# A change to a kernel

A Trainium2 kernel in raw Bass. Each change is traced through the code before it is run; then its result is given, and at the end why.

## The inputs

From the reference program:

~~~python
D_MODEL = 1024
BATCH = 1
SEQ = 512
DEPTH = 2
DEC_BATCH = 8
DEC_SEQ = 1
PAST_LEN = 1024
PAGE_SIZE = 128
HEAD_DIM = 64
ROT_DIM = HEAD_DIM // 4
ROPE_THETA = 500000.0
ATTN_SCALE = HEAD_DIM ** -0.5
A_HEADS = 12
A_KV_HEADS = 4
IDX_HEADS = 8
IDX_DIM = 64
IDX_SCALE = (IDX_HEADS * IDX_DIM) ** -0.5
TOPK_MAX = 256
B_GROUPS = ((128, 1), (512, 4), (2048, 16))
B_HEADS = 4
MEM_LEN = 256
MEM_HEADS = 4
D_FF = 2816
EPS = 1e-6
Q_BLOCK = 128
N_A = (DEPTH + 1) // 2
N_B = DEPTH // 2
A_IN = (A_HEADS + 2 * A_KV_HEADS + MEM_HEADS) * HEAD_DIM + IDX_HEADS * IDX_DIM + IDX_DIM + IDX_HEADS
A_OUT = (A_HEADS + MEM_HEADS) * HEAD_DIM
B_IN = (len(B_GROUPS) * 3 * B_HEADS + MEM_HEADS) * HEAD_DIM
B_OUT = (B_HEADS + MEM_HEADS) * HEAD_DIM
kernel_name = 'dsa_dilated_hybrid_decoder_step'
~~~

The reference program's inputs, by name, type and shape:

~~~text
x_prompt: float32 [1, 512, 1024]
x_sample: float32 [8, 1, 1024]
cache_kv_a: float32 [1, 80, 128, 2, 4, 64]
cache_kidx_a: float32 [1, 80, 128, 64]
state_kv_b1: float32 [1, 8, 128, 2, 4, 64]
state_kv_b2: float32 [1, 8, 512, 2, 4, 64]
state_kv_b3: float32 [1, 8, 1024, 2, 4, 64]
cache_mem_kv: float32 [2, 8, 256, 2, 4, 64]
page_table: int32 [8, 8]
mem_prompt: float32 [1, 256, 1024]
ffn_norm: float32 [2, 2, 1024]
w_ffn_in: float32 [2, 2, 1024, 5632]
w_ffn_out: float32 [2, 2, 2816, 1024]
mix_norm: float32 [2, 1024]
mem_norm: float32 [2, 1024]
w_mem_kv: float32 [2, 1024, 512]
w_in_a: float32 [1, 1024, 2120]
w_out_a: float32 [1, 1024, 1024]
w_in_b: float32 [1, 1024, 2560]
w_out_b: float32 [1, 512, 1024]
final_norm: float32 [1024]
~~~

## The kernel

This version passes the check below. Parts that the changes do not touch are left out, as marked.

~~~python
from contextlib import ExitStack
import concourse.bass as bass
from concourse import mybir
F32 = mybir.dt.float32
F32R = mybir.dt.float32r
I32 = mybir.dt.int32
ALU = mybir.AluOpType
ACT = mybir.ActivationFunctionType
AX_X = mybir.AxisListType.X
P = 128
D = 1024
KT = D // P
SEQ, NSAMP = 512, 8
T = SEQ + NSAMP
TH = T // 2
NBLK = SEQ // P
# ... lines 17 to 19 left out
HD = 64
MEM = 256
PAST, PAGE = 1024, 128
NPAGE = PAST // PAGE
TOPK_PROMPT, TOPK_SAMPLE = 128, 256
SCALE = HD ** -0.5
IDX_SCALE = float((8 * 64) ** -0.5)
EPS = 1e-6
NEG = -1e30
TAKEN = -3e38
# ... lines 30 to 32 left out
ROWS_A, ROWS_4 = NSAMP * 12, NSAMP * 4
PAIRS_A = [(0, 3), (1, 4), (2, 5), (6, 9), (7, 10), (8, 11)]
# ... lines 35 to 47 left out
def ring_plan():
    items, loads, last = [], [0] * SLOTS, [None] * SLOTS
    for what, kind, layer in (("key", "idx", 0), ("key", "mem", 0), ("key", "a", 0), ("value", "mem", 0),
# ... lines 51 to 53 left out
        for first in range(0, NSAMP, per):
            r = len(items)
            slot = r if kind == "idx" else (r - 2) % SLOTS
            dmas = per * NPAGE if kind in ("idx", "a") else 1
            loads[slot] += 16 * dmas
            items.append(dict(what=what, kind=kind, layer=layer, first=first, r=r, slot=slot, loaded=loads[slot],
# ... lines 60 to 79 stand in the diff
        def sb(name, shape, dt=F32):
            return ctx.enter_context(nc.sbuf_tensor(name, shape, dt))
        def sem(name):
            return ctx.enter_context(nc.semaphore(name))
        arena_at = (nc.sbuf_base + 31) // 32 * 32
        arena = sb("arena", [P, (2 * KT + 24) * T + 4 * CH])
        def placed(name, shape, dt, at):
            return nc.alloc_sbuf_tensor_at(name, shape, dt, offset=arena_at + 4 * at)
        y = sb("y", [P, KT, T])
        X_AT, ACT_AT, W_AT = 0, 2 * KT * T, (2 * KT + 24) * T
# ... lines 90 to 96 left out
        tg = sb("tg", [P, 2, T])
        tu = sb("tu", [P, 2, T])
# ... lines 99 to 102 left out
        memk = sb("memk", [P, 2, 2, MEM])
        memv = sb("memv", [P, 2, 2, MEM])
        gains = sb("gains", [P, 9, KT])
        cosf = sb("cosf", [P, T])
        sinf = sb("sinf", [P, T])
        rot = sb("rot", [P, P])
        ident = sb("ident", [P, P])
# ... lines 110 to 116 stand in the diff
        iws = sb("iws", [64, 8])
        scs = sb("scs", [P, COLS_A])
        work = sb("work", [P, COLS_A])
        tkw = sb("tkw", [P, 768])
        qblk = sb("qblk", [P, 2 * ROWS_A * NSAMP])
        ring = sb("ring", [P, 2, CH])
        ring_w = placed("ring_w", [P, 4, CH], F32, W_AT)
# ... lines 124 to 128 left out
        VALUES_AT = ACT_AT + 16 * T
        a_tiles = [tiles[:, i, :] for i in range(16)]
        a_v = placed("a_v", [P, NBLK, 256], F32, VALUES_AT)
        a_vs = placed("a_vs", [8, 256], F32, VALUES_AT + 3584)
        a_maskb = placed("a_maskb", [P, 1152], F32, VALUES_AT + 1280)
        a_sc = placed("a_sc", [P, 1152], F32, VALUES_AT + 2432)
        b_tiles = a_tiles[:14]
# ... lines 136 to 146 stand in the diff
        OUT_AT = [96, 0]
        ot = placed("ot", [P, KT, T], F32, X_AT + KT * T)
        mraw = placed("mraw", [P, KT, MEM], F32, ACT_AT)
        mh = [placed("mh0", [P, KT, MEM], F32R, ACT_AT + 2048),
              placed("mh1", [P, KT, MEM], F32R, ACT_AT + 8720)]
        ml = [placed("ml0", [P, KT, MEM], F32R, ACT_AT + 4096),
              placed("ml1", [P, KT, MEM], F32R, ACT_AT + 6144)]
# ... lines 154 to 157 left out
        ps = ctx.enter_context(nc.psum_tensor("ps", [P, 8, 512], F32))
        psf = ps[:, :, :].rearrange("p b c -> p (b c)")
# ... lines 160 to 163 left out
        const_loaded = sem("const_loaded"); rope_loaded = sem("rope_loaded")
        y_loaded = sem("y_loaded"); mem_loaded = sem("mem_loaded")
        pages_loaded = sem("pages_loaded"); ones_set = sem("ones_set")
        w_loaded = [sem("w_loaded0"), sem("w_loaded1")]
        w_head = sem("w_head"); w_rest = sem("w_rest"); w_used = sem("w_used")
        x_head = sem("x_head"); x_rest = sem("x_rest"); sq_ready = sem("sq_ready"); ssum_done = sem("ssum_done")
        rms_ready = sem("rms_ready"); rms_read = sem("rms_read"); tok_read = sem("tok_read")
        rstd_ready = sem("rstd_ready"); rtok_ready = sem("rtok_ready")
        gate_ready = sem("gate_ready"); up_ready = sem("up_ready")
        silu_ready = sem("silu_ready"); hid_ready = sem("hid_ready")
        act_head = sem("act_head"); act_rest = sem("act_rest"); y_added = sem("y_added")
        m_head = sem("m_head"); m_rest = sem("m_rest"); m_sq = sem("m_sq"); m_sum = sem("m_sum")
        m_rms = sem("m_rms"); m_sqrt = sem("m_sqrt"); m_rstd = sem("m_rstd"); m_first = sem("m_first")
        mkv_done = sem("mkv_done")
        t_ready = sem("t_ready"); raw_ready = sem("raw_ready"); rot_ready = sem("rot_ready")
        sin_ready = sem("sin_ready"); cos_ready = sem("cos_ready"); roped = sem("roped")
        v_ready = sem("v_ready"); v_done = sem("v_done"); out_first = sem("out_first")
        iw_ready = sem("iw_ready"); iw_done = sem("iw_done")
        ix_ready = sem("ix_ready"); ix_relu = sem("ix_relu"); ix_added = sem("ix_added")
        chain_done = sem("chain_done"); mask_ready = sem("mask_ready")
        six_relu = sem("six_relu"); six_sum = sem("six_sum"); six_done = sem("six_done")
        q_zeroed = sem("q_zeroed"); q_placed = sem("q_placed")
        r_loaded = [sem(f"r_loaded{i}") for i in range(SLOTS)]
        r_used = sem("r_used")
# ... lines 188 to 193 stand in the diff
        new_ready = sem("new_ready"); new_copied = sem("new_copied"); rowo_ready = sem("rowo_ready"); rowo_stored = sem("rowo_stored")
# ... lines 195 to 215 stand in the diff
        mixers = [
            dict(layer=0, norm=1, chunk=plan["in_a"], out_chunk=plan["out_a"], ntiles=16, tile0=0, rope0=0,
                 roped=A_ROPED, tiles=a_tiles, v0=0, v_units=[(0, tb) for tb in range(5)], acc=16, out_kt=8, ot0=0,
                 out0=0, mem_q=14),
            dict(layer=1, norm=4, chunk=plan["in_b"], out_chunk=plan["out_b"], ntiles=14, tile0=16, rope0=13,
                 roped=list(range(12)), tiles=b_tiles, v0=5, v_units=[(g, tb) for g in range(3) for tb in range(5)],
# ... lines 222 to 226 left out
        SEARCH_STEPS = 2 * (3 * (TOPK_PROMPT // 8 + 1) + TOPK_SAMPLE // 8 + 1)
# ... lines 228 to 269 left out
        def load_pages(eng, it):
            src = "kpool" if it["what"] == "key" else "vpool"
# ... lines 272 to 277 left out
        def _(sp):
# ... lines 279 to 292 left out
            def load_loop(n0, src, first, count, cols):
                with sp.Fori(0, count // 2) as i:
                    for b in range(2):
                        sp.wait_ge(w_head, 2 * i + (n0 + b - 1))
                        sp.wait_ge(w_rest, 2 * i + (n0 + b - 1))
# ... lines 298 to 312 left out
            def ring_loads(kind, what, layer):
                for it in items:
                    if (it["kind"], it["what"], it["layer"]) != (kind, what, layer) or it["r"] in BY_SCALAR:
                        continue
                    if it["after"] is not None:
                        sp.wait_ge(r_used, it["after"] + 1)
                    if it["slot"] >= 2:
                        sp.wait_ge(w_used, mixers[layer]["out_chunk"])
                    if kind == "a":
                        load_pages(sp, it)
                    else:
                        src = ins[f"{kind}_{what}"] if kind == "b" else ins[f"mem_{what}"][layer]
# ... lines 325 to 335 left out
            sp.wait_ge(pages_loaded, 16)
# ... lines 337 to 350 left out
            for i in range(2):
                load(plan["out_b"] + i, ins["w_out_b"][i])
            for r in range(2):
# ... lines 354 to 362 stand in the diff
            ffn_loads(3)
            for m in range(KT):
                sp.wait_ge(fin_ready, m + 1)
                sp.dma_start(outs["y"][:, m, :], y[:, m, :]).then_inc(out_written, 16)
            sp.wait_ge(out_written, 16 * (2 + 4 + 3 + KT))
            sp.wait_ge(copied, 16 * 3 * NSAMP)
        @block.tensor
        def _(pe):
# ... lines 371 to 519 left out
            def values_in(M):
# ... lines 521 to 529 left out
                    product([ps[0:rows, 2 * (i % 3), 0:256]], lambda kt: xh[:, kt, tokens(tb, g)],
                            lambda kt: xl[:, kt, tokens(tb, g)], lambda kt: [wh[:, n % 2, kt * 256:(kt + 1) * 256]],
                            lambda kt: [wl[:, n % 2, kt * 256:(kt + 1) * 256]], KT).then_inc(done, 1)
# ... lines 533 to 595 stand in the diff
                for tb in range(NBLK):
                    mm = pe.transpose(ps[:, 4, tb * 8:tb * 8 + 8], a_tiles[5][0:8, tb * P:(tb + 1) * P], ident[0:8, 0:8])
                mm = pe.matmul(ps[0:64, 5, 0:8], e8, a_tiles[5][0:8, SEQ:T], start=True, stop=True)
                mm.then_inc(iw_ready, 1)
                k = 0
                for blk in range(1, NBLK):
                    for h in range(8):
# ... lines 603 to 605 left out
                        pe.matmul(ps[:, k % 4, 0:(blk + 1) * P], a_tiles[h // 2][rows, blk * P:(blk + 1) * P],
                                  a_tiles[4][rows, 0:(blk + 1) * P], start=True, stop=True).then_inc(ix_ready, 1)
# ... lines 608 to 625 left out
            def row_scores(k):
# ... lines 627 to 631 left out
                for it in [it for it in its if it["what"] == "key"]:
                    pe.wait_ge(r_loaded[it["slot"]], it["loaded"])
                    for b in range(it["first"], it["first"] + per):
                        keys = slot(it["slot"])[:, (b - it["first"]) * kw:(b - it["first"] + 1) * kw]
# ... lines 636 to 738 left out
            A, B = mixers
            pe.wait_ge(rope_loaded, 16 * 4)
            tiles_in(A, 0, 6)
# ... lines 742 to 756 stand in the diff
            pe.wait_ge(y_added, 80)
            rms(6, 0)
        @block.scalar
        def _(act):
            def split(n, i=None):
# ... lines 762 to 765 left out
                act.activation(wh[:, n % 2, :], raw[:, n % 2, :], ACT.Copy).then_inc(w_head, 1)
# ... lines 767 to 774 left out
            def prepare(norm, m, acc=None, i=None, last=False):
# ... lines 776 to 782 left out
                act.activation(tu[:, m % 2, :], tile, ACT.Square).then_inc(sq_ready, 1)
                if not last:
                    gain = gains[:, norm, m:m + 1] if i is None else gains[:, norm, bass.ds(at, 1)]
                    to = xh[:, m, :] if i is None else xh[:, bass.ds(at, 1), :].rearrange("p a t -> p (a t)")
                    act.activation(to, tile, ACT.Identity, scale=gain).then_inc(x_head, 1)
            def root(norm, bank, tok_bank=None):
# ... lines 789 to 791 left out
                if tok_bank is not None:
                    for r, cols in ((P, slice(0, 4)), (NSAMP, slice(4, 5)), (P, slice(5, 9))):
                        a = act.activation(rtok[0:r, cols], ps[0:r, tok_bank, cols], ACT.Sqrt, bias=epsb[0:r, 0:1],
                                           scale=1.0 / D)
                    a.then_inc(tok_read, 1)
            def memory_keys_values():
                def heads(layer):
                    for kt in range(KT):
                        act.activation(mh[layer][:, kt, :], mraw[:, kt, :], ACT.Identity,
                                       scale=gains[:, 7 + layer, kt:kt + 1]).then_inc(m_head, 1)
# ... lines 802 to 809 left out
                act.activation(mrstd[:, :], ps[:, 6, 0:MEM], ACT.Sqrt, bias=epsb[:, 0:1], scale=1.0 / D).then_inc(m_sqrt, 1)
                act.activation(mrtok[:, :], ps[:, 7, 0:2], ACT.Sqrt, bias=epsb[:, 0:1], scale=1.0 / D).then_inc(m_sqrt, 1)
# ... lines 812 to 823 left out
            def ffn(f):
                n, g, acc, norm = plan[f"ffn{f}"], FT * f, FFN_ACC[f], FFN_NORM[f]
                for h in range(2):
                    count = HALF_TILES[h]
                    def in_tile(b, i):
                        act.wait_ge(gate_ready, 2 * i + (g + b + 1))
                        act.activation(tg[:, b, :], tg[:, b, :], ACT.Silu).then_inc(silu_ready, 1)
                        act.wait_ge(hid_ready, 2 * i + (g + b + 1))
                        act.activation(acth[:, bass.ds(2 * i + b, 1), :].rearrange("p a t -> p (a t)"), tg[:, b, :],
                                       ACT.Copy).then_inc(act_head, 1)
# ... lines 834 to 865 left out
            def values_in(M):
                for i, (g, tb) in enumerate(M["v_units"]):
# ... lines 868 to 870 left out
                    rows, col = NSAMP if tb == 4 else P, rtok_col(tb, g)
# ... lines 872 to 879 left out
                if M["layer"] == 0:
                    stores = ((outs["kidx"], a_tiles[4][0:64, :]), (outs["k_a"], tiles[:, 12:14, :]),
# ... lines 882 to 884 left out
                              (outs["vs_b"], b_vs[:, :, :]))
                for to, src in stores:
# ... lines 887 to 919 stand in the diff
                   .then_inc(iw_done, 1)
                k = 0
                for blk in range(1, NBLK):
                    for h in range(8):
# ... lines 924 to 926 left out
                        act.activation(tg[:, k % 2, 0:(blk + 1) * P], ps[:, k % 4, 0:(blk + 1) * P], ACT.Relu)\
                           .then_inc(ix_relu, 1)
                        k += 1
                act.wait_ge(r_used, 2)
                act.activation(work[0:64, :], psf[0:64, 0:COLS_A], ACT.Relu).then_inc(six_relu, 1)
# ... lines 932 to 938 stand in the diff
                M = mixers[ROW_LAYER[k]]
                for c in range(2):
# ... lines 941 to 947 left out
            def row_exponent(k):
# ... lines 949 to 951 left out
                act.activation(rowp[k % 2][0:rows, 0:cols], psf[0:rows, at:at + cols], ACT.Exp,
                               bias=rstat[0:rows, k % 2, 1:2], scale=SCALE, accum_out=rstat[0:rows, k % 2, 2:3])\
# ... lines 954 to 962 left out
                    w, bank = row_tiles(kind)[a][1], 6 if kind == "mem" else 4 + a // 5
# ... lines 964 to 967 left out
            def row_copy_out(k):
                nh, o = nrows(ROW_KIND[k]) // NSAMP, OUT_AT[k % 2]
                act.wait_ge(r_used, LAST_VALUES[k] + 1)
                act.activation(rowo[o:o + nh, 0:1024], psf[o:o + nh, 0:1024], ACT.Copy).then_inc(rowv_copied[k % 2], 1)
            def sample_rows(layer):
# ... lines 973 to 982 left out
                act.activation(rown[:, :, 0:rows], ps[:, 6:8, 0:rows], ACT.Copy).then_inc(new_copied, 1)
# ... lines 984 to 987 left out
            def tiles_out(M):
                act.wait_ge(rowo_stored, 2 * M["layer"] + 2)
                act.activation(acth[:, 0:M["out_kt"], SEQ:T], ot[:, 0:M["out_kt"], SEQ:T], ACT.Copy).then_inc(ot_head, 1)
# ... lines 991 to 998 left out
            A, B = mixers
            tiles_in(A, 0, 6)
# ... lines 1001 to 1015 stand in the diff
            root(6, 0)
        @block.vector
        def _(dve):
# ... lines 1019 to 1034 left out
            def invert(norm, tok=False):
                dve.wait_ge(rms_read, norm + 1)
                dve.reciprocal(rstd[:, :], rstd[:, :]).then_inc(rstd_ready, 1)
# ... lines 1038 to 1050 left out
            def memory_keys_values():
                dve.memset(ones[:, :], 1.0).then_inc(ones_set, 1)
# ... lines 1053 to 1058 left out
                def take(n):
                    layer, part = n // 2, n % 2
                    for t in range(2):
                        dve.wait_ge(w_used if t else m_first, n + 1)
                        bank = ps[:, (2 * n + t) % 4, 0:MEM]
                        if part == 0:
                            dve.tensor_tensor(memk[:, layer, t, :], bank, mrstd[:, :], ALU.mult).then_inc(mkv_done, 1)
# ... lines 1066 to 1178 left out
            def place_block(k):
                kind, layer = ROW_KIND[k], ROW_LAYER[k]
                dve.wait_ge(q_zeroed, Q_ZEROED[k])
                lo, hi = slice(0, 64), slice(64, P)
                if kind == "a":
                    for t, (ha, hb) in enumerate(PAIRS_A):
                        for parts, h in ((lo, ha), (hi, hb)):
                            dve.tensor_copy(spread(qblk, parts, (t // 3) * NSAMP * ROWS_A + h, ROWS_A + 12),
                                            a_tiles[6 + t][parts, SEQ:T]).then_inc(q_placed, 1)
                else:
                    to = qmem if kind == "mem" else qblk
                    for t in range(2 if kind == "mem" else 6):
                        src = (a_tiles[mixers[layer]["mem_q"] + t]) if kind == "mem" else b_tiles[t]
                        for half, parts in enumerate((lo, hi)):
                            dve.tensor_copy(spread(to, parts, t * NSAMP * ROWS_4 + 2 * (t % 2) + half, ROWS_4 + 4),
# ... lines 1194 to 1242 stand in the diff
                chained[0] += 1
            def settle():
                dve.wait_ge(chain_done, chained[0])
            def search_operands(which):
                if which < 4:
                    cols = slice(SC0[which], SC0[which] + (which + 1) * P)
# ... lines 1249 to 1259 left out
            def select(which):
# ... lines 1261 to 1274 left out
                if which < 4:
                    dve.tensor_scalar(out, out, -1.0, -NEG, ALU.add, ALU.mult).then_inc(mask_ready, 1)
                else:
# ... lines 1278 to 1281 left out
                    dve.tensor_scalar(scs[0:8, PAST:COLS_A], offm, found[:, 0:1], None, ALU.add)\
                       .then_inc(mask_ready, 1)
            searched = [0]
            def search_steps(count=SEARCH_STEPS):
                per = 2 * (TOPK_PROMPT // 8 + 1)
                end = min(searched[0] + max(count, 0), SEARCH_STEPS)
                for at in range(searched[0], end):
                    which, step = (1 + at // per, at % per) if at < 3 * per else (4, at - 3 * per)
                    if step // 2 < (TOPK_PROMPT if which < 4 else TOPK_SAMPLE) // 8:
                        find(which, step // 2, step % 2)
                    elif step % 2:
                        select(which)
                searched[0] = end
# ... lines 1295 to 1353 left out
            def row_copy_out(k):
                nh, o = nrows(ROW_KIND[k]) // NSAMP, OUT_AT[k % 2]
                dve.wait_ge(r_used, LAST_VALUES[k] + 1)
                dve.tensor_copy(rowo[o:o + nh, 1024:2048], psf[o:o + nh, 1024:2048]).then_inc(rowv_copied[k % 2], 1)
# ... lines 1358 to 1398 left out
            A, B = mixers
            memory_keys_values()
            ffn(0)
            dve.wait_ge(rope_loaded, 16 * 4)
            tiles_in(A, 0, 6)
            indexer()
# ... lines 1405 to 1411 stand in the diff
            ffn(1)
            ffn(2)
# ... lines 1414 to 1421 stand in the diff
            invert(6)
            dve.wait_ge(rstd_ready, 7)
            for m in range(KT):
                dve.scalar_tensor_tensor(y[:, m, :], y[:, m, :], gains[:, 6, m:m + 1], rstd[:, :], ALU.mult, ALU.mult)\
                   .then_inc(fin_ready, 1)
        @block.gpsimd
        def _(pool):
            def zero(k, buf):
                pool.memset(buf[:, :], 0.0).then_inc(q_zeroed, 1)
            def sum_squares(norm, first, last, i=None):
                for m in range(first, last):
                    more = 0 if i is None else 2 * i
                    pool.wait_ge(sq_ready, more + (KT * norm + m + 1))
                    if m == 0 and i is None:
                        pool.tensor_copy(ssum[:, :], tu[:, 0, :]).then_inc(ssum_done, 1)
                    else:
                        pool.wait_ge(ssum_done, more + (KT * norm + m))
                        pool.tensor_tensor(ssum[:, :], ssum[:, :], tu[:, m % 2, :], ALU.add).then_inc(ssum_done, 1)
# ... lines 1440 to 1454 left out
            def ropes(M):
                for j, t in enumerate(M["roped"]):
# ... lines 1457 to 1459 left out
                    pool.tensor_tensor(tile, tile, cosf[:, :], ALU.mult).then_inc(cos_ready, 1)
                    pool.wait_ge(cos_ready, k + 1)
                    pool.wait_ge(sin_ready, k + 1)
# ... lines 1463 to 1471 stand in the diff
            zero(1, qblk)
            pool.wait_ge(rms_ready, 2)
            zero("idx", qmem)
            pool.wait_ge(rope_loaded, 16 * 4)
# ... lines 1476 to 1482 stand in the diff
            pool.wait_ge(rms_ready, 5)
# ... lines 1484 to 1490 stand in the diff
           page_table, mem_prompt, ffn_norm, w_ffn_in, w_ffn_out, mix_norm, mem_norm, w_mem_kv, w_in_a, w_out_a,
           w_in_b, w_out_b, final_norm):
    import numpy as np
# ... lines 1494 to 1515 left out
    half = 4 * HD
# ... lines 1517 to 1520 left out
    cols = [iq0 + np.arange(512), ik0 + np.arange(HD), ik0 + np.arange(HD), iw0 + np.arange(8), np.full(P - 8, -1)]
# ... lines 1522 to 1524 left out
    group = lambda g, part: (3 * g + part) * half + np.arange(half)
    cols = [group(g, part) for part in (0, 1) for g in range(3)] + [9 * half + np.arange(half)]
# ... lines 1527 to 1537 left out
    def keys(c):
# ... lines 1539 to 1542 left out
    mem = np.asarray(cache_mem_kv)
# ... lines 1544 to 1594 left out
    ins = {k: nc.dram_tensor(f"in_{k}", v.shape, mybir.dt.from_np(v.dtype), kind="ExternalInput").ap() for k, v in a.items()}
# ... lines 1596 to 1618 left out
~~~

## The check

Each version is built for the chip and then run in the instruction-level simulator with its race detector on. The run must end, and the outputs must be finite and agree with the reference within bounds. A version can fail by a data race, a semaphore race, a deadlock, NaN or inf, wrong values, a read of memory that it has not written, or a refusal by the build. The simulator fills memory that was never written with NaN and refuses most reads of bytes that still belong to an earlier tile. The race detector takes semaphore waits and drains, with what follows from them, as order. Queue order serves between TensorE's matmuls and transposes, except in the row-tile case below; on another engine it does not order a compute instruction's write after an earlier compute instruction's read, whatever the distance. It also counts as data races, when nothing orders them, two engines on one PSUM bank and 32-partition quadrant, reads included; two matmuls from different row tiles of one tiling mode into one bank and quadrant; and two Pool instructions in which different Q7 cores both read or both write the same 16 partitions, the cores being counted from each operand's start partition. A wait on an engine's compute instruction covers its earlier compute instructions. Most reads of SBUF or PSUM bytes last written under another tensor's name are refused, padding included.

## Change 1, to the kernel above

~~~diff
--- before.py
+++ after.py
@@ -60,20 +60,17 @@
                               after=last[slot]))
             last[slot] = r
     return items
-def units_a():
-    units = units_mem(6)
+def pairs_a():
+    pairs = pairs_mem(6)
     for blk in range(NBLK):
-        for tile, pair in enumerate(PAIRS_A):
-            for half in range(2):
-                units.append(dict(kind="a", blk=blk, tile=tile, half=half, cols=(blk + 1) * P,
-                                  kv=2 * (tile // 3) + half, out=tile))
-    return units
-def units_mem(first_out):
-    return [dict(kind="mem", blk=blk, tile=tile, half=half, cols=MEM, kv=2 * tile + half, out=first_out + tile)
-            for blk in range(NBLK) for tile in range(2) for half in range(2)]
-def units_b():
-    return [dict(kind="b", blk=r, tile=tile, half=half, cols=768, kv=2 * tile + half, out=tile)
-            for r in range(4) for tile in range(2) for half in range(2)]
+        for tile in range(len(PAIRS_A)):
+            pairs.append(dict(kind="a", blk=blk, tile=tile, cols=(blk + 1) * P, kv=2 * (tile // 3), out=tile))
+    return pairs
+def pairs_mem(first_out):
+    return [dict(kind="mem", blk=blk, tile=tile, cols=MEM, kv=2 * tile, out=first_out + tile)
+            for blk in range(NBLK) for tile in range(2)]
+def pairs_b():
+    return [dict(kind="b", blk=r, tile=tile, cols=768, kv=2 * tile, out=tile) for r in range(4) for tile in range(2)]
 def build(nc, ins, outs):
     plan, n_chunks = chunk_plan()
     with ExitStack() as ctx:
@@ -110,7 +107,7 @@
         ones = sb("ones", [P, P])
         causal = sb("causal", [P, P])
         small = sb("small", [P, 64 + 64 + 96 + 8 + 32])
-        stats = sb("stats", [P, 4, 4])
+        stats = sb("stats", [P, 4, 8])
         rstat = sb("rstat", [P, 2, 4])
         tk = sb("tk", [P, 4, 10])
         iwt = sb("iwt", [P, NBLK, 8])
@@ -136,11 +133,12 @@
         b_v = placed("b_v", [P, 3, NBLK, 256], F32, VALUES_AT)
         b_vs = placed("b_vs", [8, 3, 256], F32, VALUES_AT + 3072)
         b_mask = [scs[:, 0:768], tkw[:, 0:768]]
-        pbuf = placed("pbuf", [P, 2048], F32, X_AT)
-        ptb = placed("ptb", [P, 2, 512], F32, X_AT + 2048)
-        diag = placed("diag", [P, 4, P], F32, X_AT + 3072)
+        pbuf = placed("pbuf", [P, 3072], F32, X_AT)
+        ptb = placed("ptb", [P, 2, 512], F32, X_AT + 3072)
+        oinv = tg[:, :, 2 * P:3 * P]
+        diag = tg[:, :, 0:2 * P].rearrange("p s (h q) -> p s h q", h=2)
         rowp = [tu[:, 0, 0:MEM], placed("rowp", [P, COLS_A], F32, X_AT)]
-        rowt = [placed("rowt_mem", [P, 2, ROWS_4], F32, X_AT + 3968),
+        rowt = [placed("rowt_mem", [P, 2, ROWS_4], F32, X_AT + 4096),
                 placed("rowt", [P, 9, ROWS_A], F32, X_AT + 1040)]
         rowo = placed("rowo", [P, NSAMP * 256], F32, X_AT + 1904)
         rown = tu[:, 1, 0:2 * ROWS_A].rearrange("p (t r) -> p t r", t=2)
@@ -188,6 +186,7 @@
         s_ready = sem("s_ready"); s_masked = sem("s_masked"); nmax_ready = sem("nmax_ready")
         exp_ready = sem("exp_ready"); den_ready = sem("den_ready"); p_ready = sem("p_ready")
         pt_ready = sem("pt_ready"); pt_copied = sem("pt_copied"); pv_done = sem("pv_done"); o_stored = sem("o_stored")
+        o_ready = sem("o_ready"); o_scale = sem("o_scale")
         row_ready = sem("row_ready"); row_max = sem("row_max"); row_exp = sem("row_exp"); row_norm = sem("row_norm")
         rowt_ready = sem("rowt_ready"); rowt_copied = sem("rowt_copied")
         rowv_copied = [sem("rowv_copied0"), sem("rowv_copied1")]
@@ -195,21 +194,27 @@
         ot_head = sem("ot_head"); ot_rest = sem("ot_rest")
         bmask_loaded = [sem("bmask_loaded0"), sem("bmask_loaded1")]
         out_written = sem("out_written"); fin_ready = sem("fin_ready"); copied = sem("copied")
-        units = [units_a(), units_mem(2) + units_b()]
+        pairs = [pairs_a(), pairs_mem(2) + pairs_b()]
         items = ring_plan()
-        ATTEND_AHEAD = {"mem": 3, "a": 3, "b": 2}
-        def place(all_units):
+        ATTEND_AHEAD = {"mem": 2, "a": 2, "b": 1}
+        def place(all_pairs):
             group = 0
-            for u, q in enumerate(all_units):
+            for u, q in enumerate(all_pairs):
                 wide = q["kind"] == "b"
-                q.update(u=u, pair=u // 2, s0=(u % 2) * 1024 if wide else (u % 4) * 512, groups=[],
-                         size=1024 if wide else 512)
-                for at in range(0, q["cols"] // P, 3 if wide else 4):
-                    q["groups"].append((group, at, min(3 if wide else 4, q["cols"] // P - at)))
+                q.update(u=u, s_at=[h * 1024 if wide else (u % 2) * 1024 + h * 512 for h in range(2)],
+                         p_at=[(u % 2) * 1536 + h * 768 if wide else (u % 2) * 1024 + h * 512 for h in range(2)],
+                         s_range=(0, 2048) if wide else ((u % 2) * 1024, (u % 2) * 1024 + 1024),
+                         p_range=((u % 2) * 1536, (u % 2) * 1536 + 1536) if wide else
+                         ((u % 2) * 1024, (u % 2) * 1024 + 1024), groups=[])
+                tiles_of = [(t, h) for t in range(q["cols"] // P) for h in range(2)]
+                for at in range(0, len(tiles_of), 4):
+                    q["groups"].append((group, tiles_of[at:at + 4]))
                     group += 1
-                q["before"] = next((v for v in reversed(all_units[:u])
-                                    if v["s0"] < q["s0"] + q["size"] and q["s0"] < v["s0"] + v["size"]), None)
-        place(units[0] + units[1])
+                for what in ("s", "p"):
+                    lo, hi = q[what + "_range"]
+                    q[what + "_before"] = next((v for v in reversed(all_pairs[:u])
+                                                if v[what + "_range"][0] < hi and lo < v[what + "_range"][1]), None)
+        place(pairs[0] + pairs[1])
         SC0 = {1: 0, 2: 256, 3: 640}
         V_AT = {0: 0, 1: 5}
         A_ROPED = [i for i in range(16) if i not in (5, 14, 15)]
@@ -354,9 +359,9 @@
                 sp.dma_start(b_mask[r], ins["mask_b"][r]).then_inc(bmask_loaded[r], 16)
             ring_loads("mem", "key", 1)
             ring_loads("b", "key", 1)
-            first_b = units[1][16]["u"]
+            first_b = pairs[1][8]["u"]
             for r in range(2, 4):
-                sp.wait_ge(s_masked, first_b + 4 * (r - 1))
+                sp.wait_ge(s_masked, 2 * (first_b + 2 * (r - 1)))
                 sp.dma_start(b_mask[r % 2], ins["mask_b"][r]).then_inc(bmask_loaded[r % 2], 16)
             ring_loads("mem", "value", 1)
             ring_loads("b", "value", 1)
@@ -533,63 +538,73 @@
                 pe.wait_ge(v_done, M["v0"] + len(M["v_units"]))
                 pe.wait_ge(roped, ropes_before(M, M["ntiles"]))
             def scores(q, layer):
-                if q["before"]:
-                    pe.wait_ge(s_masked, q["before"]["u"] + 1)
-                rows = slice(64 * q["half"], 64 * q["half"] + 64)
+                if q["s_before"]:
+                    pe.wait_ge(s_masked, 2 * (q["s_before"]["u"] + 1))
+                halves_of = [slice(64 * h, 64 * h + 64) for h in range(2)]
                 if q["kind"] == "b":
                     for g in range(3):
                         every = slice(q["blk"], SEQ, 4)
                         keys = slice(0, SEQ) if g == 0 else every
-                        at, w = q["s0"] + (0, SEQ, SEQ + P)[g], SEQ if g == 0 else P
-                        mm = pe.matmul(psf[:, at:at + w], b_tiles[2 * g + q["tile"]][rows, every],
-                                       b_tiles[6 + 2 * g + q["tile"]][rows, keys], start=True, stop=True)
+                        w = SEQ if g == 0 else P
+                        for h, rows in enumerate(halves_of):
+                            at = q["s_at"][h] + (0, SEQ, SEQ + P)[g]
+                            mm = pe.matmul(psf[:, at:at + w], b_tiles[2 * g + q["tile"]][rows, every],
+                                           b_tiles[6 + 2 * g + q["tile"]][rows, keys], start=True, stop=True)
                 else:
-                    if q["kind"] == "a":
-                        queries, keys = a_tiles[6 + q["tile"]], a_tiles[12 + q["kv"] // 2][rows, 0:q["cols"]]
-                    else:
-                        queries, keys = a_tiles[mixers[layer]["mem_q"] + q["tile"]], memk[rows, layer, q["tile"], :]
-                    mm = pe.matmul(psf[:, q["s0"]:q["s0"] + q["cols"]], queries[rows, q["blk"] * P:(q["blk"] + 1) * P],
-                                   keys, start=True, stop=True)
+                    for h, rows in enumerate(halves_of):
+                        if q["kind"] == "a":
+                            queries, keys = a_tiles[6 + q["tile"]], a_tiles[12 + q["kv"] // 2][rows, 0:q["cols"]]
+                        else:
+                            queries, keys = a_tiles[mixers[layer]["mem_q"] + q["tile"]], memk[rows, layer, q["tile"], :]
+                        mm = pe.matmul(psf[:, q["s_at"][h]:q["s_at"][h] + q["cols"]],
+                                       queries[rows, q["blk"] * P:(q["blk"] + 1) * P], keys, start=True, stop=True)
                 mm.then_inc(s_ready, 1)
-            def turn(q):
-                pe.wait_ge(p_ready, q["u"] + 1)
-                for g, at, k in q["groups"]:
-                    if g >= 2:
-                        pe.wait_ge(pt_copied, g - 1)
-                    for i in range(k):
-                        mm = pe.matmul(ps[:, 4 + g % 2, i * P:(i + 1) * P],
-                                       pbuf[:, q["s0"] + (at + i) * P:q["s0"] + (at + i + 1) * P],
-                                       diag[:, q["u"] % 4, :], start=True, stop=True)
-                    mm.then_inc(pt_ready, 1)
-            def values_of(q, layer, tile):
-                cols = slice(64 * q["kv"], 64 * q["kv"] + 64)
+            def turn(q, n):
+                g, tiles_of = q["groups"][n]
+                if n == 0:
+                    pe.wait_ge(exp_ready, 2 * (q["u"] + 1))
+                if g >= 2:
+                    pe.wait_ge(pt_copied, g - 1)
+                for i, (t, h) in enumerate(tiles_of):
+                    at = q["p_at"][h] + t * P
+                    mm = pe.transpose(ps[:, 4 + g % 2, i * P:(i + 1) * P], pbuf[:, at:at + P], ident[:, :])
+                mm.then_inc(pt_ready, 1)
+            def values_of(q, layer, tile, half):
+                cols = slice(64 * (q["kv"] + half), 64 * (q["kv"] + half) + 64)
                 if q["kind"] == "a":
                     return a_v[:, tile, cols]
                 if q["kind"] == "b":
                     return b_v[:, 0, tile, cols] if tile < NBLK else b_v[:, tile - 3, q["blk"], cols]
                 return memv[:, layer, tile, cols]
-            def weigh(q, layer):
-                if q["half"] == 0 and q["pair"] >= 2:
-                    pe.wait_ge(o_stored, q["pair"] - 1)
-                for g, at, k in q["groups"]:
-                    pe.wait_ge(pt_copied, g + 1)
-                    for i in range(k):
-                        mm = pe.matmul(ps[64 * q["half"]:64 * q["half"] + 64, 6 + q["pair"] % 2, 0:P],
-                                       values_of(q, layer, at + i), ptb[:, g % 2, i * P:(i + 1) * P],
-                                       start=(at + i == 0), stop=(at + i == q["cols"] // P - 1))
-                    mm.then_inc(pv_done, 1)
+            def weigh(q, n, layer):
+                u, (g, tiles_of) = q["u"], q["groups"][n]
+                o_at = (6 + u % 2) * 512
+                if n == 0 and u >= 2:
+                    pe.wait_ge(o_stored, u - 1)
+                pe.wait_ge(pt_copied, g + 1)
+                for i, (t, h) in enumerate(tiles_of):
+                    mm = pe.matmul(psf[64 * h:64 * h + 64, o_at:o_at + P], values_of(q, layer, t, h),
+                                   ptb[:, g % 2, i * P:(i + 1) * P], start=(t == 0), stop=(t == q["cols"] // P - 1))
+                mm.then_inc(pv_done, 1)
+                if n == len(q["groups"]) - 1:
+                    pe.wait_ge(p_ready, u + 1)
+                    for h in range(2):
+                        mm = pe.matmul(psf[64 * h:64 * h + 64, o_at + P:o_at + 2 * P], ones[:, 0:64], diag[:, u % 2, h, :],
+                                       start=True, stop=True)
+                    mm.then_inc(o_ready, 1)
             def attend(layer, us):
                 ahead = ATTEND_AHEAD[us[0]["kind"]]
                 for q in us[:ahead]:
                     scores(q, layer)
-                for k, q in enumerate(us):
-                    if k + ahead < len(us):
+                steps = [(k, n) for k, q in enumerate(us) for n in range(len(q["groups"]))]
+                for i, (k, n) in enumerate(steps):
+                    turn(us[k], n)
+                    if n == 0 and k + ahead < len(us):
                         scores(us[k + ahead], layer)
-                    turn(q)
-                    if k >= 1:
-                        weigh(us[k - 1], layer)
-                weigh(us[-1], layer)
-                pe.wait_ge(o_stored, us[-1]["pair"] + 1)
+                    if i >= 1:
+                        weigh(us[steps[i - 1][0]], steps[i - 1][1], layer)
+                weigh(us[-1], steps[-1][1], layer)
+                pe.wait_ge(o_stored, us[-1]["u"] + 1)
             def indexer():
                 pe.wait_ge(raw_ready, 6)
                 pe.wait_ge(roped, 5)
@@ -742,15 +757,15 @@
             indexer()
             tiles_in(A, 6, 16)
             values_in(A)
-            attend(0, units[0])
+            attend(0, pairs[0])
             sample_rows(0)
             tiles_out(A)
             ffn(1)
             ffn(2)
             tiles_in(B, 0, 14)
             values_in(B)
-            attend(1, units[1][:16])
-            attend(1, units[1][16:])
+            attend(1, pairs[1][:8])
+            attend(1, pairs[1][8:])
             sample_rows(1)
             tiles_out(B)
             ffn(3)
@@ -887,33 +902,26 @@
                     act.dma_start(to, src).then_inc(out_written, 16)
             def exponent(q):
                 act.wait_ge(nmax_ready, q["u"] + 1)
-                p = pbuf[:, q["s0"]:q["s0"] + q["cols"]]
-                act.activation(p, p, ACT.Exp, bias=stats[:, 1, q["u"] % 4:q["u"] % 4 + 1], scale=SCALE,
-                               accum_out=stats[:, 2, q["u"] % 4:q["u"] % 4 + 1]).then_inc(exp_ready, 1)
+                for h in range(2):
+                    p, col = pbuf[:, q["p_at"][h]:q["p_at"][h] + q["cols"]], 2 * (q["u"] % 4) + h
+                    act.activation(p, p, ACT.Exp, bias=stats[:, 1, col:col + 1], scale=SCALE,
+                                   accum_out=stats[:, 2, col:col + 1]).then_inc(exp_ready, 1)
             def copy_turned(q):
-                for g, at, k in q["groups"]:
+                for g, tiles_of in q["groups"]:
+                    w = len(tiles_of) * P
                     act.wait_ge(pt_ready, g + 1)
                     if g >= 2:
                         act.wait_ge(pv_done, g - 1)
-                    act.activation(ptb[:, g % 2, 0:k * P], ps[:, 4 + g % 2, 0:k * P], ACT.Copy).then_inc(pt_copied, 1)
-            def store(q):
-                if q["half"] == 1:
-                    act.wait_ge(pv_done, q["groups"][-1][0] + 1)
-                    b = q["blk"]
-                    cols = slice(b, SEQ, 4) if q["kind"] == "b" else slice(b * P, (b + 1) * P)
-                    act.activation(ot[:, q["out"], cols], ps[:, 6 + q["pair"] % 2, 0:P], ACT.Copy).then_inc(o_stored, 1)
+                    act.activation(ptb[:, g % 2, 0:w], ps[:, 4 + g % 2, 0:w], ACT.Copy).then_inc(pt_copied, 1)
             def attend(us):
                 ahead = ATTEND_AHEAD[us[0]["kind"]]
-                for q in us[:ahead - 1]:
-                    exponent(q)
+                exponent(us[0])
                 for k, q in enumerate(us):
-                    if k + ahead - 1 < len(us):
-                        exponent(us[k + ahead - 1])
+                    if ahead > 1 and k + 1 < len(us):
+                        exponent(us[k + 1])
                     copy_turned(q)
-                    if k >= 2:
-                        store(us[k - 2])
-                store(us[-2])
-                store(us[-1])
+                    if ahead == 1 and k + 1 < len(us):
+                        exponent(us[k + 1])
             def indexer():
                 act.wait_ge(iw_ready, 1)
                 act.activation(iwt[:, :, :].rearrange("p a b -> p (a b)"), ps[:, 4, 0:32], ACT.Copy, scale=IDX_SCALE)\
@@ -932,7 +940,7 @@
             def outputs_head(k):
                 M = mixers[ROW_LAYER[k]]
                 act.wait_ge(out_written, 16 * (2 + 4 if M["layer"] == 0 else 2 + 4 + 3))
-                act.wait_ge(o_stored, units[M["layer"]][-1]["pair"] + 1)
+                act.wait_ge(o_stored, pairs[M["layer"]][-1]["u"] + 1)
                 for kt in range(M["out_kt"]):
                     act.activation(acth[:, kt, 0:SEQ], ot[:, kt, 0:SEQ], ACT.Copy).then_inc(ot_head, 1)
             def weights_head(k):
@@ -1001,15 +1009,15 @@
             indexer()
             tiles_in(A, 6, 16)
             values_in(A)
-            attend(units[0])
+            attend(pairs[0])
             sample_rows(0)
             tiles_out(A)
             ffn(1)
             ffn(2)
             tiles_in(B, 0, 14)
             values_in(B)
-            attend(units[1][:16])
-            attend(units[1][16:])
+            attend(pairs[1][:8])
+            attend(pairs[1][8:])
             sample_rows(1)
             tiles_out(B)
             ffn(3)
@@ -1194,49 +1202,61 @@
                                             src[parts, SEQ:T]).then_inc(q_placed, 1)
             def attend(us, extra=None):
                 def masked(q):
-                    u, col = q["u"], q["u"] % 4
+                    u, col = q["u"], 2 * (q["u"] % 4)
                     dve.wait_ge(s_ready, u + 1)
-                    if q["before"]:
-                        dve.wait_ge(pt_ready, q["before"]["groups"][-1][0] + 1)
+                    if q["p_before"]:
+                        dve.wait_ge(pt_ready, q["p_before"]["groups"][-1][0] + 1)
                     if u >= 4:
                         dve.wait_ge(p_ready, u - 3)
-                    w, s0 = q["cols"], q["s0"]
-                    out, src = pbuf[:, s0:s0 + w], psf[:, s0:s0 + w]
-                    if q["kind"] == "mem":
-                        dve.tensor_scalar(out, src, 1.0, TAKEN, ALU.mult, ALU.max, accum_out=stats[:, 0, col:col + 1])\
-                           .then_inc(s_masked, 1)
-                    elif q["kind"] == "a" and q["blk"] == 0:
-                        dve.tensor_tensor_reduce(out, src, causal[:, :], 1.0, NEG, ALU.add, ALU.max,
-                                                 stats[:, 0, col:col + 1]).then_inc(s_masked, 1)
-                    else:
-                        if q["kind"] == "a":
-                            search_steps(2 * (TOPK_PROMPT // 8 + 1) * q["blk"] - searched[0])
-                            dve.wait_ge(mask_ready, q["blk"])
-                            mask = a_maskb[:, SC0[q["blk"]]:SC0[q["blk"]] + w]
+                    w = q["cols"]
+                    if q["kind"] == "a" and q["blk"] > 0:
+                        search_steps(2 * (TOPK_PROMPT // 8 + 1) * q["blk"] - searched[0])
+                        dve.wait_ge(mask_ready, q["blk"])
+                        mask = a_maskb[:, SC0[q["blk"]]:SC0[q["blk"]] + w]
+                    elif q["kind"] == "a":
+                        mask = causal[:, :]
+                    elif q["kind"] == "b":
+                        dve.wait_ge(bmask_loaded[q["blk"] % 2], 16 * (q["blk"] // 2 + 1))
+                        mask = b_mask[q["blk"] % 2]
+                    for h in range(2):
+                        out = pbuf[:, q["p_at"][h]:q["p_at"][h] + w]
+                        src = psf[:, q["s_at"][h]:q["s_at"][h] + w]
+                        most = stats[:, 0, col + h:col + h + 1]
+                        if q["kind"] == "mem":
+                            dve.tensor_scalar(out, src, 1.0, TAKEN, ALU.mult, ALU.max, accum_out=most).then_inc(s_masked, 1)
                         else:
-                            dve.wait_ge(bmask_loaded[q["blk"] % 2], 16 * (q["blk"] // 2 + 1))
-                            mask = b_mask[q["blk"] % 2]
-                        dve.tensor_tensor_reduce(out, src, mask, 1.0, NEG, ALU.add, ALU.max,
-                                                 stats[:, 0, col:col + 1]).then_inc(s_masked, 1)
-                    dve.wait_ge(s_masked, u + 1)
-                    dve.tensor_scalar(stats[:, 1, col:col + 1], stats[:, 0, col:col + 1], -SCALE, None, ALU.mult)\
+                            dve.tensor_tensor_reduce(out, src, mask, 1.0, NEG, ALU.add, ALU.max, most).then_inc(s_masked, 1)
+                    dve.wait_ge(s_masked, 2 * (u + 1))
+                    dve.tensor_scalar(stats[:, 1, col:col + 2], stats[:, 0, col:col + 2], -SCALE, None, ALU.mult)\
                        .then_inc(nmax_ready, 1)
                 def inverse(q):
-                    col = q["u"] % 4
-                    dve.wait_ge(exp_ready, q["u"] + 1)
-                    dve.reciprocal(stats[:, 3, col:col + 1], stats[:, 2, col:col + 1]).then_inc(den_ready, 1)
+                    col = 2 * (q["u"] % 4)
+                    dve.wait_ge(exp_ready, 2 * (q["u"] + 1))
+                    dve.reciprocal(stats[:, 3, col:col + 2], stats[:, 2, col:col + 2]).then_inc(den_ready, 1)
+                def store(q):
+                    u, b = q["u"], q["blk"]
+                    cols = slice(b, SEQ, 4) if q["kind"] == "b" else slice(b * P, (b + 1) * P)
+                    dve.wait_ge(o_ready, u + 1)
+                    o_at = (6 + u % 2) * 512
+                    dve.tensor_copy(oinv[:, u % 2, :], psf[:, o_at + P:o_at + 2 * P]).then_inc(o_scale, 1)
+                    dve.wait_ge(o_scale, u + 1)
+                    dve.tensor_tensor(ot[:, q["out"], cols], psf[:, o_at:o_at + P], oinv[:, u % 2, :], ALU.mult)\
+                       .then_inc(o_stored, 1)
                 ahead = ATTEND_AHEAD[us[0]["kind"]]
                 for q in us[:ahead]:
                     masked(q)
-                for q in us[:ahead - 1]:
-                    inverse(q)
-                for k in range(len(us)):
-                    if k + ahead - 1 < len(us):
-                        inverse(us[k + ahead - 1])
+                for k, q in enumerate(us):
                     if k + ahead < len(us):
                         masked(us[k + ahead])
                     if extra:
                         extra(k)
+                    inverse(q)
+                    if extra:
+                        extra(k)
+                    if k >= 2:
+                        store(us[k - 2])
+                for q in us[-2:]:
+                    store(q)
             chained = [0]
             def chain(ins):
                 ins.then_inc(chain_done, 1)
@@ -1405,7 +1425,7 @@
             tiles_in(A, 6, 16)
             values_in(A)
             place_rows(A, (0, 1))
-            attend(units[0], lambda k: search_steps(1))
+            attend(pairs[0], lambda k: search_steps(1))
             search_steps()
             sample_rows(0)
             tiles_out(A)
@@ -1414,8 +1434,8 @@
             tiles_in(B, 0, 14)
             values_in(B)
             place_rows(B, (2, 3))
-            attend(units[1][:16])
-            attend(units[1][16:])
+            attend(pairs[1][:8])
+            attend(pairs[1][8:])
             sample_rows(1)
             tiles_out(B)
             ffn(3)
@@ -1463,9 +1483,14 @@
                     pool.tensor_tensor(tile, tile, tg[:, k % 2, :], ALU.add).then_inc(roped, 1)
             def diagonals(us):
                 for q in us:
-                    pool.wait_ge(den_ready, q["u"] + 1)
-                    pool.tensor_scalar(diag[:, q["u"] % 4, :], ident[:, :], stats[:, 3, q["u"] % 4:q["u"] % 4 + 1], None,
-                                       ALU.mult).then_inc(p_ready, 1)
+                    u = q["u"]
+                    pool.wait_ge(den_ready, u + 1)
+                    if u >= 2:
+                        pool.wait_ge(o_ready, u - 1)
+                    for h in range(2):
+                        col = 2 * (u % 4) + h
+                        d = pool.tensor_scalar(diag[:, u % 2, h, :], ident[:, :], stats[:, 3, col:col + 1], None, ALU.mult)
+                    d.then_inc(p_ready, 1)
             A, B = mixers
             sum_squares(0, 0, KT)
             ffn(0)
@@ -1476,7 +1501,7 @@
             ropes(A)
             pool.wait_ge(r_used, 2)
             zero(0, qmem)
-            diagonals(units[0])
+            diagonals(pairs[0])
             sum_squares(2, 0, KT)
             ffn(1)
             ffn(2)
@@ -1484,7 +1509,7 @@
             zero(3, qblk)
             zero(2, qmem)
             ropes(B)
-            diagonals(units[1])
+            diagonals(pairs[1])
             sum_squares(5, 0, KT)
             ffn(3)
 def kernel(x_prompt, x_sample, cache_kv_a, cache_kidx_a, state_kv_b1, state_kv_b2, state_kv_b3, cache_mem_kv,
~~~

### Trace

1. The hunks in order:
- Units become pairs: 8 mem + 24 a in layer 0, 8 mem + 8 b in layer 1, so `u` runs 0 to 47.
- `stats` grows to [P,4,8].
- `pbuf` is 3072 words, `ptb` sits at X_AT+3072, `rowt_mem` at +4096; `diag` and `oinv` become views of `tg`.
- `o_ready` and `o_scale` are new.
- `place` gives `s_at`, `p_at`, groups of up to four (tile, half), `s_before`, `p_before`; ahead is 2, 2, 1.
- SP mask waits count `s_masked` by two per pair.
- PE: scores for both halves, transposes by `ident`, `weigh` per group, then a ones × diag product into the same bank.
- ACT: two exponents per pair, no store; `outputs_head` waits on `o_stored`.
- DVE: masks, inverse, and the store. Pool: two diagonals per pair.

2. Space in X. `pbuf` 0..3072, `ptb` 3072..4096, `rowt_mem` 4096..4160 (2 × 32). KT·T = 4160, where `ot` begins, so nothing spills. `rowo` covers 1904..3952 and overlaps `ptb`, but PE ends `attend` with `pe.wait_ge(o_stored, us[-1]["u"] + 1)`, so row work that follows PE's row scores comes after the last read of `pbuf` and `ptb`. `stats` adds 64 bytes per partition; the total cannot be formed because `CH` is not printed.

3. Is `tg` still in use when Pool writes `diag` for u=0? Pool waits `den_ready` 1, from DVE after `exp_ready` 2, from ACT after `nmax_ready` 1, from DVE after `s_ready` 1, from PE after `pe.wait_ge(roped, ropes_before(M, M["ntiles"]))`. Each wait covers the signalling engine's earlier compute instructions, so rope and indexer use of `tg` lies before it. In layer 1 the same chain applies. During attention the printed lines put only `diag` (columns 0..255) and `oinv` (256..383) there, under the one tensor name.

4. Score banks. Mem and a: even u uses banks 0 (half 0) and 1 (half 1), odd u banks 2 and 3. Halves are different row tiles (rows 0 and 64); do they meet in a bank? Not within a pair. For b, half 0 takes columns 0..767 (banks 0, 1) and half 1 1024..1791 (banks 2, 3). At u=40 half 0 enters bank 1, where mem half 1 wrote, but `s_before` is u=39 and PE waits `s_masked` 80, after DVE has read it. For b each pair waits for the preceding one. Each matmul's width is at most 512 and stays in one bank.

5. `pbuf` reuse. Mem/a: `p_before` is u-2. b: u=40 takes 0..1535, `p_before` 39; u=41 takes 1536..3071, overlapping u=39's 1024..2047, so 39 again; u=42 gets 40. DVE waits for the last `pt_ready` of that pair, and `turn` had waited `exp_ready` 2(u+1), so the in-place exponents are ordered too.

6. `stats` reuse at distance four. DVE `masked(u)` waits `p_ready` u-3, i.e. pair u-4's diagonals. That implies Pool's read of row 3, DVE's `inverse` (row 2) and earlier nmax (row 0), and ACT's exponents (row 1). ACT's row 2 write at u follows `nmax_ready` u+1, after that wait. On DVE itself nmax waits `s_masked` 2(u+1).

7. Transposes and `ptb`. Groups: mem 1, a blocks 1, 1, 2, 2, b 3. Group g lands in bank 4+g%2 after `pt_copied` g-1 and ACT overwrites `ptb[g%2]` after `pv_done` g-1: both mean group g-2 is finished. Widths reach 512, exactly one slot. `ident` is the third operand, as in the indexer's transpose.

8. Accumulation in bank 6+u%2. Halves alternate, each with start at t=0. Could half 1's start erase half 0's bits? The Trainium skill's PSUM page states that clearing goes by bank and 32-partition quadrant; half 0 covers partitions 0..63, half 1 64..127, so no. The ones × diag product starts in columns 128..255 of the same quadrants: it clears bits, not data, and the sums in columns 0..127 are already finished. K is 128, so these are not different row tiles.

9. Arithmetic. ones[:,0:64]ᵀ × diag gives, on each of 64 partitions, 1/den of query q in column q. The output is [head dim, query], so multiplying by `oinv` normalises the right axis, per half. `kv + half` reproduces the old heads; b uses 2·tile+half.

10. DVE store. `tensor_copy` PSUM to `oinv`, then a wait on `o_scale`, then one PSUM and one SBUF input: legal. `oinv[u%2]` is overwritten after the read by pair u-2 on the same engine; does queue order have to serve? No: `o_ready` u+1 follows PE's wait `o_stored` u-1, which is that read's completion. The same wait separates PE's bank writes from DVE's reads.

11. Pool. `diag[u%2]` waits `o_ready` u-1, so pair u-2's product is complete. `p_ready` on the second instruction covers the first. Operands are all SBUF.

12. Deadlock with ahead 2, at a middle k. PE: turn(k,0), scores(k+2), weigh(k-1,last), turn(k,1), weigh(k,0). Weigh(k-1,last) needs `inverse(k-1)`, which follows `masked(k+1)`, needing turn(k-1,last) and scores(k+1): both earlier. Weigh(k,0) needs store(k-2), in DVE's trip k after `masked(k+2)`, which needs turn(k,last); with two groups that precedes weigh(k,0), and with one group weigh(k) comes after turn(k+1,0). It closes. ACT's exponent(k+1) needs only `masked(k+1)`.

13. With ahead 1 and three groups: weigh(k,0) comes after turn(k,1), before turn(k,2). Store(k-2) follows `masked(k+1)`, which needs scores(k+1) and `pt_ready` of k-1 or older, not turn(k,2). ACT copies all of k, needing weigh(k,0) for the third, then exponent(k+1), before turn(k+1,0). The last two stores come after the loop, and PE's final wait reaches 40, then 48.

14. The rest. SP: `s_masked` 84 and 88 with first_b=40 mean two pairs per mask. `outputs_head` waits 32 and 48; ACT's copy of `ot` is thereby ordered after DVE's stores. `extra` called twice only advances the search sooner; `masked` still forces the needed steps. Waits in left-out lines cannot be checked.

15. No fault was found. The riskiest new access is DVE and Pool reusing `tg` in mid-layer; for first use the `roped` wait before the scores closes it, and for reuse the `o_stored` and `o_ready` waits. The forecast is a pass, with residual doubt from unseen lines.

Verdict before the run: it passes the check (chance of passing: 86 in 100).

### Result

The version passed the check. It also gave the right result on a Trainium2 chip.

## Why change 1 passed

A near version failed with a data race:

~~~text
PsumBankConflict: PSUM bank conflict (core 0): DVE READ(ps) and the earlier PE WRITE(ps) both use PSUM bank 7, partitions 0-31, and nothing orders them: the earlier instruction is PE instruction #4373 and engine DVE is only synchronized with PE instructions through #4362.
Prior Instruction I-5715 :  PE Matmult wait:S[p_ready]>=2 out=[dt.float32@ps_set+3968:[[4096, 64], [1, 128]]] in=[dt.float32@tg_set+520:[[1040, 128], [1, 128]], dt.float32@ones_set:[[128, 128], [1, 64]]] start_tensor_calc=True stop_tensor_calc=True tile_size=(128, 64) tile_position=(0, 0) 
[cut]
~~~

From that version to this one (the hunks that bear on the fault; 5 others are left out):

~~~diff
--- before.py
+++ after.py
@@ -581,5 +579,5 @@
             def weigh(q, n, layer):
                 u, (g, tiles_of) = q["u"], q["groups"][n]
-                o_at = 7 * 512 + (u % 2) * 256
+                o_at = (6 + u % 2) * 512
                 if n == 0 and u >= 2:
                     pe.wait_ge(o_stored, u - 1)
@@ -1241,5 +1238,5 @@
                     cols = slice(b, SEQ, 4) if q["kind"] == "b" else slice(b * P, (b + 1) * P)
                     dve.wait_ge(o_ready, u + 1)
-                    o_at = 7 * 512 + (u % 2) * 256
+                    o_at = (6 + u % 2) * 512
                     dve.tensor_copy(oinv[:, u % 2, :], psf[:, o_at + P:o_at + 2 * P]).then_inc(o_scale, 1)
                     dve.wait_ge(o_scale, u + 1)
~~~

The place where it could most easily have broken is the output bank. DVE's `store(u)` reads PSUM while PE may already be working on pair u+1, because `weigh` waits only for `o_stored` u-1, the store of pair u-2.

That wait suffices because `o_at = (6 + u % 2) * 512` puts neighbouring pairs in banks 6 and 7. Pair u shares a bank only with pairs an even number apart, and those are the ones the wait orders.

The near version had `o_at = 7 * 512 + (u % 2) * 256`: different columns, same bank. Its PE instruction #4373 waits `p_ready` 2, so it belongs to u=1. It writes from 3968 = 3584 + 256 + 128, which is u=1's ones × diag product in bank 7. The DVE read is likely in `store(0)`, released by `o_ready` 1; the message does not print that instruction. The message says DVE is synchronized with PE only through #4362.

The deciding rule is in the check and in the Trainium skill's PSUM page: two engines on one bank and 32-partition quadrant collide even at disjoint columns.

The trace in hindsight. The forecast was right. Steps 8 and 10 decided it, though incompletely. Step 10 says the `o_stored` u-1 wait "separates PE's bank writes from DVE's reads"; that holds only for pairs sharing a bank, and the trace had "bank 6+u%2" in step 8 without saying that neighbouring pairs need it. Step 15 ranked the `tg` reuse as riskiest, while the near version broke on the PSUM bank. Steps 2 and 3 rest partly on left-out lines about row work and `ropes_before`; the pass settles for this build the space that step 2 could not total. The chip run reports a right result too.

To carry over. When results alternate between two PSUM places and the writer waits only for the reader of the result two back, check that the two places are different banks (or quadrants), not just different columns of one bank.
